# A change to a kernel

A Trainium2 kernel in raw Bass. Each change is traced through the code before it is run; then its result is given, and at the end why.

## The inputs

From the reference program:

~~~python
D_MODEL = 1024
BATCH = 1
SEQ = 512
DEPTH = 1
N_META = 16
GRID_W = 64
NA_WIN_ROWS = 8
NA_WIN_COLS = 16
NA_HEADS = 8
NA_HEAD_DIM = 64
NA_WIDTH = NA_HEADS * NA_HEAD_DIM
GLA_HEADS = 4
GLA_DK = 64
GLA_DV = 128
GLA_KW = GLA_HEADS * GLA_DK
GLA_VW = GLA_HEADS * GLA_DV
GLA_GATE_RANK = 16
GLA_GATE_TAU = 16.0
GLA_CHUNK = 64
MIX_WIDTH = NA_WIDTH + GLA_VW
IN_COLS = 3 * NA_WIDTH + 2 * GLA_KW + 2 * GLA_VW + 2 * GLA_GATE_RANK
D_FF = 2816
CONV_W = 3
RMS_EPS = 1e-6
N_HEADS = 8
HEAD_DIM = 64
ATTN_WIDTH = N_HEADS * HEAD_DIM
IDX_HEADS = 8
IDX_DIM = 64
TOPK_MAX = 256
Q_BLOCK = 128
CONV_CH = 512
CONV_WIDTH = 31
D_FF_2 = -(-8 * D_MODEL // (3 * 256)) * 256
N_MOD = 6
EPS = 1e-6
_drawn_inputs = setup_inputs
def setup_inputs(seed=0):
    out = dict(first_inputs(seed))
    for name, value in second_inputs(seed + 1).items():
        if name != "x":
            out[name + "_2"] = value
    return out
def setup_inputs(seed=0):
    import zlib
    import numpy as np
    out = dict(_drawn_inputs(seed))
    spreads = {}
    factors = {'ffn_conv_b': 3.201,
     'norm_mix_g_2': 8.0,
     'b_dw_2': 23.913,
     'conv_ln_g_2': 37.753,
     'conv_ln_b_2': 39.032,
     'norm_ffn_g_2': 8.0,
     'b_ada_2': 4.335,
     'norm_final_g_2': 7.697}
    for name, (base, spread) in spreads.items():
        noise = np.random.default_rng([zlib.crc32(name.encode()), seed]).standard_normal(out[name].shape)
        drawn = base * np.exp(spread * noise) if base else spread * noise
        out[name] = __import__('jax').numpy.asarray(drawn.astype(out[name].dtype))
    for name, factor in factors.items():
        out[name] = (out[name] * factor).astype(out[name].dtype)
    return out
~~~

## The kernel

This version passes the check below. Parts that the changes do not touch are left out, as marked.

~~~python
import numpy as np
import concourse.bass as bass
from concourse import mybir
from contextlib import ExitStack
F32 = mybir.dt.float32
F32R = mybir.dt.float32r
I32 = mybir.dt.int32
ALU = mybir.AluOpType
ACT = mybir.ActivationFunctionType
AX = mybir.AxisListType
P = 128
D = 1024
KD = D // P
SEQ = 512
META = 16
T = META + SEQ
EPS = 1e-6
GRID_W, GRID_R = 64, 8
# ... lines 19 to 31 left out
RING = 3
BLK = 8
ADA_RING = 4
# ... lines 35 to 48 left out
U0 = {}
_at = 0
for _n, _w in UNITS:
    U0[_n] = _at
    _at += _w
NUNIT = _at
T0 = {}
_at = 0
for _n, _w in UNITS:
    T0[_n] = _at
# ... lines 59 to 66 left out
def build(nc, wstream, ada, hT, vecs, consts, masks, scanm, bias, up, out):
    ctx = ExitStack()
    with ctx:
        def sb(name, shape, at, dt=F32):
            return nc.alloc_sbuf_tensor_at(name, shape, dt, offset=at)
# ... lines 72 to 79 left out
        uhi = sb("uhi", [P, KD, T], at, F32R); at += KD * T * 4
        ulo = sb("ulo", [P, KD, T], at, F32R); at += KD * T * 4
        raw = sb("raw", [P, RING, BLK * P], at); at += RING * BLK * P * 4
        whi = sb("whi", [P, RING, BLK * P], at, F32R); at += RING * BLK * P * 4
        wlo = sb("wlo", [P, RING, BLK * P], at, F32R); at += RING * BLK * P * 4
        vec = sb("vec", [P, NVEC], at); at += -(-4 * NVEC // 64) * 64
        ident = sb("ident", [P, P], at); at += 512
# ... lines 87 to 90 left out
        def arena(offset):
            return A0 + offset
# ... lines 93 to 101 left out
        rinv = small[:, 96:104]
        ssn = small[:, 104:105]
        rstdn = small[:, 105:106]
        top8 = small[:, 112:120]
        row_sum = small[:, 120:136].rearrange("p (b h) -> p b h", b=2)
        o = 0
# ... lines 108 to 113 stand in the diff
        KEND = o
        kend = sb("kend", [P, 4, T], arena(o)); o += 8448
        QDEC = o
        qdec = sb("qdec", [P, 4, T], arena(o)); o += 8448
        KINV = o
        kinv = sb("kinv", [P, 4, T], arena(o)); o += 8448
# ... lines 120 to 122 left out
        TX = o
# ... lines 124 to 136 left out
        S = sb("S", [P, 2, NCHUNK, 2, DV], U_AT + 10240)
# ... lines 138 to 143 left out
        vT = sb("vT", [P, 4, T], arena(TX))
# ... lines 145 to 171 left out
        q2 = sb("q2_", [P, 4, SEQ], arena(20992))
        k2 = sb("k2_", [P, 4, SEQ], arena(29184))
        qi2 = sb("qi2_", [P, 4, SEQ], arena(37376))
        ki2 = sb("ki2_", [P, SEQ], arena(45568))
        v2 = sb("v2_", [P, 4, 512], arena(47616))
# ... lines 177 to 179 left out
        wi2 = sb("wi2_", [P, 4, 8], arena(55808))
# ... lines 181 to 184 left out
        pt2 = sb("pt2", [P, 2, SEQ], arena(83072))
        otok2 = sb("otok2", [P, 512], arena(87168))
        sq4 = sb("sq4", [P, 2, T], arena(76928))
        ub4 = sb("ub4", [P, 2, T], arena(81152))
        rstd4 = sb("rstd4", [P, T], arena(85376))
        dtab = sb("dtab", [P, 896], arena(89216))
# ... lines 191 to 196 stand in the diff
        G = ctx.enter_context(nc.psum_tensor("G", [P, 2, 2, 512], F32))
        B4 = ctx.enter_context(nc.psum_tensor("B4", [P, 4, 512], F32))
        def norm_halves(W):
            return (1, W) if W <= 512 else (2, W // 2)
        ROWS4 = [(0, META + SEQ // 2), (META + SEQ // 2, SEQ // 2)]
# ... lines 202 to 209 left out
        def _(sp):
# ... lines 211 to 219 left out
            for n in range(RING):
                load_unit(n, n, None)
            sp.dma_start(ident[:, :], consts[:, 0:P]).then_inc(s["ident_in"], 16)
# ... lines 223 to 228 left out
            with sp.Fori(1, NUNIT // RING) as i:
                for r in range(RING):
                    load_unit(RING * i + r, r, RING * i + r - (RING - 1))
            for n in range(NUNIT // RING * RING, NUNIT):
                load_unit(n, n % RING, n - (RING - 1))
# ... lines 234 to 238 left out
        def _(pool):
            pool.memset(one_col[:, :], 1.0).then_inc(s["one_col"], 1)
            pool.wait_ge(s["one_col"], 1)
            def split_unit(n, i, arrived):
                pool.wait_ge(s[f"unit_in{i}"], arrived)
                pool.tensor_tensor(whi[:, i, :], raw[:, i, :], one_col[:, 0:1].broadcast_to([P, BLK * P]),
                                   ALU.mult).then_inc(s["unit_hi"], 1)
                pool.wait_ge(s["unit_hi"], n + 1)
                pool.tensor_tensor(wlo[:, i, :], raw[:, i, :], whi[:, i, :].bitcast(F32), ALU.subtract)\
                    .then_inc(s["unit_split"], 1)
            for n in range(RING):
                split_unit(n, n, 16)
            with pool.Fori(1, NUNIT // RING) as i:
                for r in range(RING):
                    pool.wait_ge(s["unit_used"], RING * i + r - (RING - 1))
                    split_unit(RING * i + r, r, 16 * i + 16)
            for n in range(NUNIT // RING * RING, NUNIT):
                pool.wait_ge(s["unit_used"], n - (RING - 1))
                split_unit(n, n % RING, 16 * (n // RING) + 16)
        @block.tensor
        def _(pe):
            def sums(norm):
                r, W = NORMS[norm]
                nh, hw = norm_halves(W)
                for k in range(KD):
                    pe.wait_ge(s["sq_done"], KD * r + k + 1)
                    for x in range(nh):
                        last = pe.matmul(B4[:, x, 0:hw], ones[:, :], scratch(norm)[0][:, k % 2, x * hw:(x + 1) * hw],
# ... lines 267 to 270 left out
            def unit_ready(n):
                pe.wait_ge(s["unit_split"], n + 1)
            def tile_free(t, at_least=2):
                pe.wait_ge(s["evac_done"], t - 1)
            def product(dst, slot, blocks, hi, lo, off, W, first=True, last=True, ready=None, halves=None):
                nh, hw = norm_halves(W)
                halves = halves or [(x * hw, hw) for x in range(nh)]
                for i, (b, k) in enumerate(blocks):
                    if ready:
                        ready(k)
                    for j, (w, u) in enumerate(((whi, hi), (whi, lo), (wlo, hi))):
                        for x, (x0, xw) in enumerate(halves):
                            ins = pe.matmul(dst[:, x, 0:xw], w[:, slot, b * P:(b + 1) * P],
                                            u[:, k, off + x0:off + x0 + xw],
                                            start=(first and i == 0 and j == 0),
                                            stop=(last and i == len(blocks) - 1 and j == 2))
                return ins
            def fm_tile(n, t, off=0, W=T, group=None, halves=None):
                unit_ready(n)
                if t >= 2:
                    tile_free(t)
# ... lines 292 to 306 stand in the diff
                for i in range(dict(UNITS)[name]):
                    fm_tile(U0[name] + i, T0[name] + i, group="mix_pre" if name == "z" else None)
            pe.wait_ge(s["up_in"], 16)
            pe.wait_ge(s["evac_done"], T0["z"] + 1)
            def gate_logits(j):
                if j >= 2:
                    pe.wait_ge(s["gate_x"], j - 1)
                for x in range(2):
                    last = pe.matmul(B4[:, 2 * (j % 2) + x, 0:T // 2], upt[:, j * P:(j + 1) * P],
                                     zT[:, x * (T // 2):(x + 1) * (T // 2)], start=True, stop=True)
# ... lines 317 to 353 stand in the diff
                    bank = 2 * (i % 2) + d
                    if i >= 2:
                        pe.wait_ge(s["state_done"], 4 * (i - 1))
                    else:
                        pe.wait_ge(s["by_token_done"], 10)
                    for hh in range(GLA_H):
                        hp, par = hh // 2, hh % 2
                        last = pe.matmul(B4[par * DK:(par + 1) * DK, bank, hp * DV:(hp + 1) * DV],
                                         kendT[p0:p0 + n, tile, (2 * d + hp) * P + par * DK:(2 * d + hp) * P + (par + 1) * DK],
                                         vgl[p0:p0 + n, tile, hh * DV:(hh + 1) * DV], start=True, stop=True)
                    last.then_inc(s["ds_ps"], 1)
            pe.wait_ge(s["state_done"], 4 * (NCHUNK - 1))
            for i in range(5):
                n, t0 = (P, META + P * i) if i < 4 else (META, 0)
                if i >= 2:
                    pe.wait_ge(s["amat_done"], i - 1)
                for par in range(2):
                    bank = 2 * (i % 2) + par
                    for d in range(2):
                        for hp in range(2):
                            last = pe.matmul(B4[0:n, bank, (2 * d + hp) * P:(2 * d + hp) * P + n],
                                             kinv[par * DK:(par + 1) * DK, 2 * d + hp, t0:t0 + n],
                                             qdec[par * DK:(par + 1) * DK, 2 * d + hp, t0:t0 + n],
# ... lines 377 to 381 left out
                if i == 0:
                    pe.wait_ge(s["evac_done"], T0["g_gl"] + 4)
                chunks = (2 * i + 1, 2 * i + 2) if i < 4 else (0,)
                for par in range(2):
                    for hp in range(2):
                        hh = 2 * hp + par
                        pe.matmul(G[:, i % 2, par, hp * P:hp * P + n], vgl[0:n, i, hh * DV:(hh + 1) * DV],
                                  Amat[0:n, i % 2, (2 * par + hp) * P:(2 * par + hp) * P + n],
                                  start=True, stop=False)
                        for x, c in enumerate(chunks):
# ... lines 392 to 408 left out
            def na_scores(st):
# ... lines 410 to 413 left out
                for par in range(2):
                    bank = 2 * (st % 2) + par
# ... lines 416 to 483 left out
            for i in range(8):
                fm_tile(U0["w_o"] + i, T0["w_o"] + i, FT0, FT, group="mix" if i == 0 else None)
            sums("mix_post")
            sums("ffn_pre")
            def ffn_pair(name, p, x, group=None, W=FT):
                for half in range(2):
                    n = U0[name] + 2 * p + half
                    t = T0[name] + 2 * p + half
                    pe.wait_ge(s["unit_split"], n + 1)
                    pe.wait_ge(s["evac_done"], t - 1)
                    product(G[:, (T0[name] + half) % 2], (U0[name] + 2 * x + half) % RING, [(k, k) for k in range(KD)],
                            uhi, ulo, 0, W,
                            ready=(lambda k: split_ready(group, k)) if group and half == 0 else None)\
                        .then_inc(s["unit_used"], 1)
# ... lines 498 to 503 left out
            def ffn_out(name):
                pe.wait_ge(s["ylow_done"], JF * (1 if name == "ffn_out" else 2))
                with pe.Fori(0, KD // 2) as i:
                    for r in range(2):
                        for x in range(3):
                            pe.wait_ge(s["unit_split"], 6 * i + (U0[name] + 3 * r + x + 1))
                            if x == 0:
                                pe.wait_ge(s["evac_done"], 2 * i + (T0[name] + r - 1))
                            ks = range(BLK * x, min(BLK * (x + 1), JF))
                            product(G[:, (T0[name] + r) % 2], (U0[name] + 3 * r + x) % RING,
                                    [(k - BLK * x, k) for k in ks], yhi, ylo, 0, SEQ, first=(x == 0), last=(x == 2))\
                                .then_inc(s["unit_used"], 1)
# ... lines 516 to 520 left out
            for m in range(NMOD * KD):
                last = pe.matmul(B4[:, 3, m:m + 1], ada_acc[:, m * P:(m + 1) * P], ones[:, 0:1], start=True, stop=True)
            last.then_inc(s["mod_ps"], 1)
            sums("mix2")
            for i in range(8):
                fm_tile(U0["u2"] + i, T0["u2"] + i, 0, SEQ, group="mix2" if i == 0 else None)
# ... lines 527 to 566 stand in the diff
                par = hh % 2
                if q >= 2:
                    pe.wait_ge(s["s2_read"], q - 1)
                elif q == 0:
                    pe.wait_ge(s["ln_read"], 1)
                    pe.wait_ge(s["lnv_read"], 1)
                pe.matmul(B4[:, q % 2, 0:P * (b + 1)], q2[par * 64:(par + 1) * 64, hh // 2, P * b:P * (b + 1)],
                          k2[par * 64:(par + 1) * 64, hh // 2, 0:P * (b + 1)], start=True, stop=True)\
                    .then_inc(s["s2_ps"], 1)
            def transposes2(q):
# ... lines 577 to 580 left out
                for c in range(b + 1):
                    last = pe.transpose(G[:, q % 2, 1, c * P:(c + 1) * P], S2[:, q % 3, c * P:(c + 1) * P], ident[:, :])
                last.then_inc(s["t2_ps"], 1)
            def values2(q):
# ... lines 585 to 588 left out
                for c in range(b + 1):
                    last = pe.matmul(B4[:, 2 + b % 2, hh * 64:(hh + 1) * 64], pt2[:, q % 2, c * P:(c + 1) * P],
                                     v2[:, c, hh * 64:(hh + 1) * 64], start=(c == 0), stop=(c == b))
                last.then_inc(s["o2_ps"], 1)
            def turn2(b):
                pe.wait_ge(s["otok2_done"], b + 1)
                for f in range(4):
                    last = pe.transpose(B4[:, 2 + b % 2, f * P:(f + 1) * P], otok2[:, f * P:(f + 1) * P], ident[:, :])
                last.then_inc(s["turned2"], 1)
            for q in range(37):
                if q < 32:
                    scores2(q)
                    if q % 4 == 1:
                        gate_tile("gb2", q // 4)
# ... lines 603 to 608 left out
            for i in range(8):
                n, hi, lo = U0["proj2"] + i, (ah, ch)[i % 2], (al, cl)[i % 2]
                unit_ready(n)
                if i == 0:
                    pe.wait_ge(s["al_done"], 16)
                    pe.wait_ge(s["evac_done"], T0["proj2"])
                if i == 1:
                    pe.wait_ge(s["cl_done"], 4)
                for ct in range(2):
                    t = T0["proj2"] + 2 * i + ct
                    pe.wait_ge(s["evac_done"], t - 3)
                    last = product(G[:, t % 2, (t // 2) % 2:(t // 2) % 2 + 1], n % RING, [(4 * ct + k, k) for k in range(4)],
                                   hi, lo, 0, SEQ)
                last.then_inc(s["unit_used"], 1)
            for i in range(8):
# ... lines 624 to 626 left out
                if i < 2:
                    pe.wait_ge(s["evac_done"], T0["out2"])
                product(G[:, t % 2], n % RING, [(k, k) for k in range(KD)], mh, ml, 0, SEQ,
                        ready=(lambda k: pe.wait_ge(s["ml_done"], k + 1)) if i == 0 else None)\
                    .then_inc(s["unit_used"], 1)
# ... lines 632 to 636 left out
        def _(act):
            def squares(norm, src, ready):
                r, W = NORMS[norm]
                for k in range(KD):
# ... lines 641 to 643 left out
                    act.activation(scratch(norm)[0][:, k % 2, 0:W], src(k), ACT.Square).then_inc(s["sq_done"], 1)
            def root(norm):
# ... lines 646 to 649 left out
                act.activation(rstd[:, 0:W].rearrange("p (x w) -> p x w", x=nh), B4[:, 0:nh, 0:hw], ACT.Ln,
                               bias=v("eps"), scale=1.0 / D).then_inc(s["ln_done"], 1)
                act.wait_ge(s["ln_done"], r + 1)
                act.activation(rstd[:, 0:W], rstd[:, 0:W], ACT.Exp, scale=-0.5).then_inc(s["rstd_done"], 1)
            def high(group, norm, off, shift=None):
                W = NORMS[norm][1]
                for k in range(KD):
                    act.wait_ge(s["u_done"], KD * {"mix_pre": 0, "ffn_pre": 1, "mix2": 2, "ffn2": 3}[norm] + k + 1)
                    if shift is None:
                        ins = act.activation(uhi[:, k, off:off + W], scratch(norm)[1][:, k % 2, 0:W], ACT.Copy)
                    else:
                        ins = act.activation(uhi[:, k, off:off + W], scratch(norm)[1][:, k % 2, 0:W], ACT.Identity,
                                             bias=shift(k))
                    ins.then_inc(s["uhi_done"], 1)
            def tile_ready(n):
                act.wait_ge(s["unit_used"], n + 1)
            def evac(name, i, dst, func=ACT.Copy, rows=P, W=T, **kw):
                n, t = U0[name] + i, T0[name] + i
                nh, hw = norm_halves(W)
                tile_ready(n)
                act.activation(dst.rearrange("p (x w) -> p x w", x=nh), G[0:rows, t % 2, 0:nh, 0:hw], func, **kw)\
                    .then_inc(s["evac_done"], 1)
# ... lines 672 to 678 left out
            evac("z", 0, zT[:, :], rows=32)
            for i in range(2):
                evac("q_gl", i, qgl[:, i, :])
            for i in range(2):
                evac("k_gl", i, kgl[:, i, :])
            def gate(j):
                b = j % 2
                act.wait_ge(s["gate_x"], j + 1)
                act.activation(te[:, b, :], tx[:, b, :], ACT.Abs).then_inc(s["act_step"], 1)
                act.wait_ge(s["act_step"], 2 * j + 1)
                act.activation(te[:, b, :], te[:, b, :], ACT.Exp, scale=-1.0).then_inc(s["act_step"], 1)
# ... lines 690 to 692 left out
                act.activation(te[:, b, :], kend[:, j, :], ACT.Exp, scale=1.0 / 16).then_inc(s["gate_eb"], 1)
                ends = (META - 1, META + CHUNK - 1) if j < 2 else (0, META)
                act.activation(dec[:, j, 0:1], kend[:, j, ends[0]:ends[0] + 1], ACT.Exp, scale=1.0 / 16)
                act.activation(dec[:, j, 1:NCHUNK], kend[:, j, ends[1]:ends[1] + CHUNK * (NCHUNK - 2) + 1:CHUNK], ACT.Exp,
                               scale=1.0 / 16)
                act.wait_ge(s["gate_used"], 2 * j + 1)
# ... lines 699 to 714 stand in the diff
                to = dst[:, META:T].rearrange("p (c r) -> p r c", r=GRID_R)
                act.activation(dst[:, 0:META], G[:, t % 2, 0, 0:META], ACT.Copy)
# ... lines 717 to 729 stand in the diff
                n = P if i < 4 else META
                act.wait_ge(s["by_token_ps"], i + 1)
                act.activation(vna[0:n, i, :], B4[0:n, i % 4, :], ACT.Copy).then_inc(s["by_token_done"], 1)
            for i in range(5):
                n = P if i < 4 else META
                act.wait_ge(s["by_token_ps"], i + 6)
                if i == 0:
                    act.wait_ge(s["unit_used"], U0["g_gl"] + 4)
                act.activation(kendT[0:n, i, :], B4[0:n, (i + 5) % 4, :], ACT.Copy).then_inc(s["by_token_done"], 1)
            for i in range(5):
                n, t0 = (P, META + P * i) if i < 4 else (META, 0)
                act.wait_ge(s["ogl_ps"], i + 1)
                for par in range(2):
                    ins = act.activation(oT[:, par:4:2, t0:t0 + n],
                                         G[:, i % 2, par, 0:2 * P].rearrange("p (a n) -> p a n", a=2)[:, :, 0:n], ACT.Copy)
                ins.then_inc(s["ogl_done"], 1)
            act.wait_ge(s["ogl_done"], 5)
            for hh in range(GLA_H + 1):
# ... lines 748 to 751 left out
                if hh >= 1:
# ... lines 753 to 756 left out
                    act.activation(grs[:, g % 2, :].rearrange("p (x w) -> p x w", x=2), G[:, g % 2, :, 0:T // 2], ACT.Ln,
                                   bias=v("eps"), scale=1.0 / DV).then_inc(s["gln_done"], 1)
                    act.wait_ge(s["gln_done"], g + 1)
                    act.activation(grs[:, g % 2, :], grs[:, g % 2, :], ACT.Exp, scale=-0.5).then_inc(s["grs_done"], 1)
# ... lines 761 to 771 left out
            def na_turned(a, n=P):
                act.wait_ge(s["na_turned"], a + 1)
                for f in range(4):
                    if a < 4:
                        dst = onaT[:, f, META:T].rearrange("p (r c) -> p c r", r=GRID_R)[:, 16 * a:16 * a + 16, :]
                        src = G[:, 1, a % 2, f * P:(f + 1) * P].rearrange("p (c r) -> p c r", r=GRID_R)
                    else:
                        dst, src = onaT[:, f, 0:META], G[:, 1, 0, f * P:f * P + n]
                    ins = act.activation(dst, src, ACT.Copy, scale=v("na_gain", f))
                ins.then_inc(s["na_evac"], 1)
            def na_root(a, n=P):
# ... lines 783 to 785 left out
                act.activation(rstdn[0:n], ssn[0:n], ACT.Ln, bias=vec[0:n, VCOL["eps"]:VCOL["eps"] + 1],
                               scale=1.0 / 512).then_inc(s["na_ln"], 1)
                act.wait_ge(s["na_ln"], a + 1)
                act.activation(rstdn[0:n], rstdn[0:n], ACT.Exp, scale=-0.5).then_inc(s["na_rstd"], 1)
            def na_pt_evac(st):
# ... lines 791 to 795 left out
                act.activation(pt[0:META, st % 2, 0, 384:512], G[0:META, 0, 0, 384:512], ACT.Copy).then_inc(s["na_pt0"], 1)
# ... lines 797 to 808 left out
            act.activation(pt[0:META, 0, 0, 0:P], B4[0:META, 2, 0:P], ACT.Copy).then_inc(s["meta_pt"], 1)
            na_root(4, META)
            na_turned(4, META)
            for k in range(KD):
                if k < 4:
                    src = onaT[:, k, :]
                else:
                    act.wait_ge(s["ogl_out"], k - 3)
                    src = oT[:, k - 4, :]
                if k == 0:
                    act.wait_ge(s["na_evac"], 5)
                act.activation(uhi[:, k, :], src, ACT.Copy).then_inc(s["uhi_done"], 1)
# ... lines 821 to 823 left out
            squares("mix_post", lambda k: m1[:, k, :], lambda k: act.wait_ge(s["evac_done"], T0["w_o"] + k + 1))
# ... lines 825 to 828 left out
            def ffn_evac(name, p, x, half, dst, func=ACT.Copy, W=FT):
                act.wait_ge(s["unit_used"], U0[name] + 2 * p + (half + 1))
                nh, hw = norm_halves(W)
                act.activation(dst.rearrange("p (x w) -> p x w", x=nh), G[:, (T0[name] + half) % 2, 0:nh, 0:hw], func)\
                    .then_inc(s["evac_done"], 1)
# ... lines 834 to 843 left out
            def ffn_high(p, x, before):
                act.wait_ge(s["yf_done"], p + (before + 1))
                act.wait_ge(s["yf_done"], 1)
                act.activation(yhi[:, bass.ds(p, 1), :].rearrange("p a n -> p (a n)"), yf[:, x, :], ACT.Copy)\
# ... lines 848 to 853 left out
            for c in range(KD):
# ... lines 855 to 859 left out
                act.wait_ge(s["unit_used"], U0["ffn_out"] + 3 * c + 3)
                act.activation(m2[:, c, :], G[:, t % 2, 0, :], ACT.Copy).then_inc(s["evac_done"], 1)
            squares("ffn_post", lambda k: m2[:, k, :], lambda k: act.wait_ge(s["evac_done"], T0["ffn_out"] + k + 1))
            root("ffn_post")
            act.wait_ge(s["mod_ps"], 1)
            act.activation(mod, B4[:, 3, 0:NMOD * KD], ACT.Copy).then_inc(s["mod_done"], 1)
# ... lines 866 to 871 left out
            for j in range(4):
                evac("u2", 2 * j, z2[:, j, CONV_W - 1:CONV_W - 1 + SEQ], W=SEQ)
                if j >= 2:
                    act.wait_ge(s["z_done"], j - 1)
                evac("u2", 2 * j + 1, sgm[:, j % 2, :], ACT.Sigmoid, W=SEQ)
# ... lines 877 to 897 stand in the diff
                act.wait_ge(s["idx_ps"], e + 1)
                if e >= 2:
                    act.wait_ge(s["idx_acc"], e - 1)
# ... lines 901 to 913 stand in the diff
            act.activation(lnr[:, :], lnr[:, :], ACT.Exp, scale=-0.5).then_inc(s["lnr_done"], 1)
            for j in range(4):
                act.wait_ge(s["lnx_done"], j + 1)
                if j >= 2:
                    act.wait_ge(s["cl_done"], j - 1)
# ... lines 919 to 925 stand in the diff
            def exp2(q):
                b, hh = q // 8, q % 8
                act.wait_ge(s["nmx2"], q + 1)
                if hh == 0 and b >= 2:
                    act.wait_ge(s["rinv2"], b - 1)
                act.activation(S2[:, q % 3, 0:P * (b + 1)], S2[:, q % 3, 0:P * (b + 1)], ACT.Exp,
                               bias=nmx[:, q % 3:q % 3 + 1], accum_out=row_sum[:, b % 2, hh:hh + 1]).then_inc(s["p2_done"], 1)
            def pt2_evac(q):
# ... lines 934 to 937 left out
                act.activation(pt2[:, q % 2, 0:P * (b + 1)], G[:, q % 2, 1, 0:P * (b + 1)], ACT.Copy)\
                    .then_inc(s["pt2_done"], 1)
            for q in range(37):
                if q < 32 and q % 4 == 1:
# ... lines 942 to 944 left out
                    evac("gb2", i, sgb[i // 4][:, i % 4, :], W=SEQ)
# ... lines 946 to 949 left out
                if q >= 12 and q % 8 == 4:
                    b = q // 8 - 1
                    act.wait_ge(s["turned2"], b + 1)
                    for f in range(4):
                        act.activation(ah[:, f, P * b:P * (b + 1)], B4[:, 2 + b % 2, f * P:(f + 1) * P], ACT.Copy)\
                            .then_inc(s["ah_done"], 1)
            act.wait_ge(s["evac_done"], T0["gb2"] + 8)
            for half in sgb:
                act.activation(half[:, :, :], half[:, :, :], ACT.Sigmoid).then_inc(s["sgb_done"], 1)
            for i in range(4):
                for br in range(2):
                    tile_ready(U0["proj2"] + 2 * i + br)
                    if i >= 1:
                        act.wait_ge(s["ml_done"], 2 * i)
                    for ct in range(2):
                        t = T0["proj2"] + 4 * i + 2 * br + ct
                        act.activation(yab[:, 2 * br + ct, :], G[:, t % 2, (t // 2) % 2, :], ACT.Copy)\
                            .then_inc(s["evac_done"], 1)
                for ct in range(2):
                    c = 2 * i + ct
                    act.wait_ge(s["mrg_done"], c + 1)
                    act.activation(mh[:, c, :], yab[:, ct, :], ACT.Copy).then_inc(s["mh_done"], 1)
            def residual_tiles(name, per, scale, before, rt):
                for c in range(KD):
                    t = T0[name] + c
                    act.wait_ge(s["unit_used"], U0[name] + per * (c + 1))
                    if c >= 2:
                        act.wait_ge(s["h_done"], before + c - 1)
                    act.activation(rt[:, c % 2, :], G[:, t % 2, 0, :], ACT.Copy, scale=scale(c)).then_inc(s["evac_done"], 1)
# ... lines 979 to 997 left out
        def _(dve):
            step = [0]
            def link(ins):
                step[0] += 1
                ins.then_inc(s["dve_step"], 1)
                dve.wait_ge(s["dve_step"], step[0])
            def normalise(norm, group, off, hoff, gain, shift=None):
# ... lines 1005 to 1008 left out
                for k in range(KD + 1):
# ... lines 1010 to 1014 left out
                    if k >= 1:
                        q = k - 1
                        dve.wait_ge(s["uhi_done"], base + q + 1)
                        if shift is None:
                            ins = dve.tensor_tensor(ulo[:, q, off:off + W], ub[:, q % 2, 0:W],
                                                    uhi[:, q, off:off + W].bitcast(F32), ALU.subtract)
                        else:
                            ins = dve.scalar_tensor_tensor(ulo[:, q, off:off + W], ub[:, q % 2, 0:W], shift(q),
                                                           uhi[:, q, off:off + W].bitcast(F32), ALU.add, ALU.subtract)
                        ins.then_inc(s["ulo_done"], 1)
# ... lines 1025 to 1036 left out
            for j in range(4):
                b, hp, fwd = j % 2, j % 2, j < 2
                dve.wait_ge(s["gate_ps"], j + 1)
                dve.tensor_scalar(tx[:, b, :].rearrange("p (x w) -> p x w", x=2), B4[:, 2 * b:2 * b + 2, 0:T // 2],
                                  v("gate_bias", j), None, ALU.add).then_inc(s["gate_x"], 1)
# ... lines 1042 to 1046 left out
                if j == 0:
                    dve.wait_ge(s["evac_done"], T0["k_gl"] + 2)
# ... lines 1049 to 1061 left out
                dve.tensor_tensor(kend[:, j, :], kgl[:, hp, :], tx[:, b, :], ALU.mult).then_inc(s["kend_done"], 1)
            dve.wait_ge(s["unit_used"], U0["g_gl"] + 4)
# ... lines 1064 to 1091 left out
            dve.wait_ge(s["evac_done"], T0["g_gl"] + 4)
# ... lines 1093 to 1099 left out
            def na_soft(st):
# ... lines 1101 to 1104 left out
                bank = 2 * (st % 2)
# ... lines 1106 to 1163 left out
            for k in range(KD):
                dve.wait_ge(s["uhi_done"], KD * SPLITS["mix"] + k + 1)
                src = onaT[:, k, :] if k < 4 else oT[:, k - 4, :]
                dve.tensor_tensor(ulo[:, k, :], src, uhi[:, k, :].bitcast(F32), ALU.subtract).then_inc(s["ulo_done"], 1)
# ... lines 1168 to 1171 left out
            def conv3(p, x, half, early):
                src, dst = ((av, tv), (ag, tg))[half]
                w = lambda k: vec[:, bass.ds(VCOL["cw"] + 44 * k + half + 2 * p, 1)]
                taps = [src[:, x, META - FT0 - 1 + k:META - FT0 - 1 + k + SEQ] for k in range(3)]
                dve.wait_ge(s["evac_done"], 2 * p + (T0["ffn_in"] + half + 1))
# ... lines 1177 to 1204 left out
            for m in range(NMOD * KD):
# ... lines 1206 to 1208 left out
                if k == 0:
                    ins = dve.tensor_scalar(acc, ada_in[:, m % ADA_RING, :], csilu[:, k:k + 1], None, ALU.mult)
                else:
                    dve.wait_ge(s["ada_used"], m - NMOD + 1)
                    ins = dve.scalar_tensor_tensor(acc, ada_in[:, m % ADA_RING, :], csilu[:, k:k + 1], acc,
                                                   ALU.mult, ALU.add)
                ins.then_inc(s["ada_used"], 1)
# ... lines 1216 to 1223 left out
            for j in range(4):
                dve.wait_ge(s["evac_done"], T0["u2"] + 2 * j + 2)
# ... lines 1226 to 1237 left out
            for j in range(4):
                k = CONV_W - 1
                dve.wait_ge(s["tap_done"], 4 * k + (j - 3))
                dve.scalar_tensor_tensor(cacc[:, j, :], z2[:, j, k:k + SEQ], v("w_dw", 4 * k + j), cacc[:, j, :],
                                         ALU.mult, ALU.add).then_inc(s["conv31_done"], 1)
# ... lines 1243 to 1249 stand in the diff
                    dve.wait_ge(s["relu_done"], e + 1)
                    r = sgm[:, e % 2, 0:P * (b + 1)]
                    w = wi2[:, b, j:j + 1]
                    if j == 0:
                        ins = dve.tensor_scalar(scx(b), r, w, None, ALU.mult)
                    else:
                        ins = dve.scalar_tensor_tensor(scx(b), r, w, scx(b), ALU.mult, ALU.add)
                    ins.then_inc(s["idx_acc"], 1)
# ... lines 1258 to 1260 left out
            for j in range(4):
                dve.scalar_tensor_tensor(cacc[:, j, :], B4[:, 0, :], -1.0 / CONV_CH, cacc[:, j, :], ALU.mult, ALU.add)\
# ... lines 1263 to 1285 left out
            def soft2(q):
# ... lines 1287 to 1294 left out
                dve.scalar_tensor_tensor(x, B4[:, q % 2, 0:W], 64 ** -0.5, x, ALU.mult, ALU.add).then_inc(s["s2_read"], 1)
# ... lines 1296 to 1320 left out
            for i in range(4):
                dve.wait_ge(s["evac_done"], T0["proj2"] + 4 * (i + 1))
# ... lines 1323 to 1333 left out
            def add_residual(name, rt):
                for c in range(KD):
                    dve.wait_ge(s["evac_done"], T0[name] + c + 1)
# ... lines 1337 to 1339 left out
            def ffn2_dve(p, x):
                dve.wait_ge(s["evac_done"], 2 * p + (T0["ffn_in2"] + 2))
# ... lines 1342 to 1352 left out
def _columns(w, cols):
    cols = list(cols)
# ... lines 1355 to 1370 left out
def layout(x):
# ... lines 1372 to 1380 left out
    q2, k2, v2, qi, ki, wi, u2, ga, gb = np.cumsum([0, 512, 512, 512, 512, 64, 8, 1024, 1024])
# ... lines 1382 to 1406 left out
    ident = np.eye(P, dtype=np.float32)
# ... lines 1408 to 1410 left out
        lo, W = na_window(a)
# ... lines 1412 to 1446 left out
~~~

## The check

Each version is built for the chip and then run in the instruction-level simulator with its race detector on. The run must end, and the outputs must be finite and agree with the reference within bounds. A version can fail by a data race, a semaphore race, a deadlock, NaN or inf, wrong values, a read of memory that it has not written, or a refusal by the build. The simulator fills memory that was never written with NaN and refuses most reads of bytes that still belong to an earlier tile. The race detector takes semaphore waits and drains, with what follows from them, as order. Queue order serves between TensorE's matmuls and transposes, except in the row-tile case below; on another engine it does not order a compute instruction's write after an earlier compute instruction's read, whatever the distance. It also counts as data races, when nothing orders them, two engines on one PSUM bank and 32-partition quadrant, reads included; two matmuls from different row tiles of one tiling mode into one bank and quadrant; and two Pool instructions in which different Q7 cores both read or both write the same 16 partitions, the cores being counted from each operand's start partition. A wait on an engine's compute instruction covers its earlier compute instructions. Most reads of SBUF or PSUM bytes last written under another tensor's name are refused, padding included.

## Change 1, to the kernel above

~~~diff
--- before.py
+++ after.py
@@ -108,6 +108,7 @@
         qna = sb("qna", [P, 4, T], arena(o)); o += 8448
         kna = sb("kna", [P, 4, T], arena(o)); o += 8448
         vna = sb("vna", [P, 5, 512], arena(o)); o += 10240
+        vglT = sb("vglT", [P, 4, T], arena(o - 10240))
         vgl = sb("vgl", [P, 5, 512], arena(o)); o += 10240
         sg = sb("sg", [P, 4, T], arena(o)); o += 8448
         biasn = sb("biasn", [P, NA_H, 48 * 8], arena(o)); o += 12288
@@ -191,6 +192,8 @@
         caus = sb("caus", [P, P], arena(92800))
         ah = sb("ah", [P, 4, SEQ], arena(93312), F32R)
         al = sb("al", [P, 4, SEQ], arena(101504), F32R)
+        v2T = sb("v2T", [P, 4, SEQ], arena(93312))
+        wi2T = sb("wi2T", [8, SEQ], arena(101504))
         lnt = sb("lnt", [P, 2, SEQ], arena(109696))
         lnr = sb("lnr", [P, SEQ], arena(113792))
         res = sb("res", [P, KD, SEQ], U_AT)
@@ -292,15 +295,6 @@
                 product(G[:, t % 2], n % RING, [(k, k) for k in range(KD)], uhi, ulo, off, W,
                         ready=(lambda k: split_ready(group, k)) if group else None, halves=halves)\
                     .then_inc(s["unit_used"], 1)
-            def tm_tile(n, t, places, cols=P):
-                unit_ready(n)
-                tile_free(t)
-                for dst, tok in places:
-                    for k in range(KD):
-                        for j, (w, u) in enumerate(((whi, uhi), (whi, ulo), (wlo, uhi))):
-                            ins = pe.matmul(dst, tok(u, k), w[:, n % RING, k * P:k * P + cols],
-                                            start=(k == 0 and j == 0), stop=(k == KD - 1 and j == 2))
-                ins.then_inc(s["unit_used"], 1)
             pe.wait_ge(s["ones_in"], 16)
             sums("mix_pre")
             for name in ("z", "q_gl", "k_gl"):
@@ -317,37 +311,39 @@
                 last.then_inc(s["gate_ps"], 1)
             gate_logits(0)
             gate_logits(1)
-            def natural(t):
-                return [(G[:, t % 2, 0, i * P:(i + 1) * P],
-                         lambda u, k, i=i: u[:, k, META + i * P:META + (i + 1) * P]) for i in range(4)] \
-                    + [(G[0:META, t % 2, 1, 0:P], lambda u, k: u[:, k, 0:META])]
-            for i in range(4):
-                tm_tile(U0["v_gl"] + i, T0["v_gl"] + i, natural(T0["v_gl"] + i))
+            def by_token(sig, src, i, bank):
+                n, t0 = (P, META + P * i) if i < 4 else (META, 0)
+                for f in range(4):
+                    last = pe.transpose(B4[0:n, bank, f * P:(f + 1) * P], src[:, f, t0:t0 + n], ident[:, :])
+                last.then_inc(s[sig], 1)
+            for i in range(4):
+                fm_tile(U0["v_gl"] + i, T0["v_gl"] + i)
                 if i < 2:
                     gate_logits(i + 2)
-            for name in ("q_na", "k_na", "v_na"):
-                for i in range(4):
-                    fm_tile(U0[name] + i, T0[name] + i, halves=ROWS4)
+            for i in range(4):
+                fm_tile(U0["q_na"] + i, T0["q_na"] + i, halves=ROWS4)
+            pe.wait_ge(s["gate_x"], 4)
+            pe.wait_ge(s["ident_in"], 16)
+            for i in range(4):
+                fm_tile(U0["k_na"] + i, T0["k_na"] + i, halves=ROWS4)
+                by_token("vgl_ps", vglT, i, i)
+            for i in range(4):
+                fm_tile(U0["v_na"] + i, T0["v_na"] + i, halves=ROWS4)
+                if i == 0:
+                    pe.wait_ge(s["vgl_done"], 1)
+                    by_token("vgl_ps", vglT, 4, 0)
             for i in range(4):
                 fm_tile(U0["g_gl"] + i, T0["g_gl"] + i)
-            pe.wait_ge(s["ident_in"], 16)
             pe.wait_ge(s["evac_done"], T0["v_na"] + 4)
             for i in range(5):
-                n, t0 = (P, META + P * i) if i < 4 else (META, 0)
+                pe.wait_ge(s["vgl_done"], 5)
                 if i >= 4:
                     pe.wait_ge(s["by_token_done"], i - 3)
-                for f in range(4):
-                    last = pe.transpose(B4[0:n, i % 4, f * P:(f + 1) * P], vT[:, f, t0:t0 + n], ident[:, :])
-                last.then_inc(s["by_token_ps"], 1)
-            for j in range(4):
-                pe.wait_ge(s["kend_done"], j + 1)
+                by_token("by_token_ps", vT, i, i % 4)
+            pe.wait_ge(s["kend_done"], 4)
             for i in range(5):
-                n, t0 = (P, META + P * i) if i < 4 else (META, 0)
                 pe.wait_ge(s["by_token_done"], i + 2)
-                for j in range(4):
-                    last = pe.transpose(B4[0:n, (i + 5) % 4, j * P:(j + 1) * P], kend[:, j, t0:t0 + n], ident[:, :])
-                last.then_inc(s["by_token_ps"], 1)
-            pe.wait_ge(s["evac_done"], T0["v_gl"] + 4)
+                by_token("by_token_ps", kend, i, (i + 5) % 4)
             for i in range(NCHUNK - 1):
                 for d, c in ((0, i), (1, NCHUNK - 1 - i)):
                     tile, p0, n, _t = chunk_place(c)
@@ -527,40 +523,45 @@
             for i in range(4):
                 fm_tile(U0["qi2"] + i, T0["qi2"] + i, 0, SEQ)
             fm_tile(U0["ki2"], T0["ki2"], 0, SEQ)
-            def blocks(t, cols=P):
-                return [(G[:, t % 2, 0, i * P:i * P + cols], lambda u, k, i=i: u[:, k, i * P:(i + 1) * P])
-                        for i in range(4)]
-            tm_tile(U0["wi2"], T0["wi2"], blocks(T0["wi2"], 8), 8)
-            for name in ("q2", "k2"):
+            fm_tile(U0["wi2"], T0["wi2"], 0, SEQ)
+            for name in ("q2", "k2", "v2"):
                 for i in range(4):
                     fm_tile(U0[name] + i, T0[name] + i, 0, SEQ)
-            for i in range(4):
-                tm_tile(U0["v2"] + i, T0["v2"] + i, blocks(T0["v2"] + i))
+                    if name == "q2" and i == 1:
+                        for f in range(4):
+                            last = pe.transpose(B4[:, 0, 8 * f:8 * f + 8], wi2T[:, f * P:(f + 1) * P], ident[0:8, 0:8])
+                        last.then_inc(s["wi2_ps"], 1)
             def gate_tile(name, i):
                 fm_tile(U0[name] + i, T0[name] + i, 0, SEQ)
+            gate_tile("ga2", 0)
+            pe.wait_ge(s["wi2_done"], 1)
+            for i in range(4):
+                for f in range(4):
+                    last = pe.transpose(B4[:, i, f * P:(f + 1) * P], v2T[:, f, i * P:(i + 1) * P], ident[:, :])
+                last.then_inc(s["v2_ps"], 1)
             for e in range(24):
                 b, j = 1 + e // 8, e % 8
                 par = j % 2
-                if e == 0:
-                    pe.wait_ge(s["evac_done"], T0["wi2"] + 1)
-                if e >= 4:
+                if e < 4:
+                    pe.wait_ge(s["v2_done"], e + 1)
+                else:
                     pe.wait_ge(s["relu_done"], e - 3)
                 pe.matmul(B4[:, e % 4, 0:P * (b + 1)], qi2[par * 64:(par + 1) * 64, j // 2, P * b:P * (b + 1)],
                           ki2[par * 64:(par + 1) * 64, 0:P * (b + 1)], start=True, stop=True)\
                     .then_inc(s["idx_ps"], 1)
                 if e % 6 == 5:
-                    gate_tile("ga2", e // 6)
+                    gate_tile("ga2", e // 6 + 1)
             pe.wait_ge(s["relu_done"], 24)
             for j in range(4):
                 pe.wait_ge(s["conv31_done"], j + 1)
                 last = pe.matmul(B4[:, 0, :], ones[:, :], cacc[:, j, :], start=(j == 0), stop=(j == 3))
             last.then_inc(s["ln_ps"], 1)
-            gate_tile("ga2", 4)
+            gate_tile("ga2", 5)
             for j in range(4):
                 pe.wait_ge(s["lnsq_done"], j + 1)
                 last = pe.matmul(B4[:, 1, :], ones[:, :], lnt[:, j % 2, :], start=(j == 0), stop=(j == 3))
                 last.then_inc(s["lnsq_used"], 1)
-            for i in range(5, 8):
+            for i in range(6, 8):
                 gate_tile("ga2", i)
             def scores2(q):
                 b, hh = q // 8, q % 8
@@ -699,16 +700,9 @@
                 act.activation(te[:, b, :], kend[:, j, :], ACT.Exp, scale=-1.0 / 16).then_inc(s["gate_eb"], 1)
                 act.wait_ge(s["gate_b"], 2 * j + 2)
                 act.activation(tx[:, b, :], tx[:, b, :], ACT.Exp, scale=1.0 / 16).then_inc(s["gate_ed"], 1)
-            def evac_tokens(name, i, dst):
-                t = T0[name] + i
-                tile_ready(U0[name] + i)
-                act.activation(dst[:, 0:4, i * P:(i + 1) * P],
-                               G[:, t % 2, 0, :].rearrange("p (a n) -> p a n", a=4), ACT.Copy)
-                act.activation(dst[0:META, 4, i * P:(i + 1) * P], G[0:META, t % 2, 1, 0:P], ACT.Copy)\
-                    .then_inc(s["evac_done"], 1)
             for i in range(4):
                 gate(i)
-                evac_tokens("v_gl", i, vgl)
+                evac("v_gl", i, vglT[:, i, :])
             def evac_columns(name, i, dst):
                 t = T0[name] + i
                 tile_ready(U0[name] + i)
@@ -717,13 +711,20 @@
                 act.activation(to[:, 0:4, :], G[:, t % 2, 0, META:META + 256].rearrange("p (r c) -> p r c", r=4), ACT.Copy)
                 act.activation(to[:, 4:8, :], G[:, t % 2, 1, 0:256].rearrange("p (r c) -> p r c", r=4), ACT.Copy)\
                     .then_inc(s["evac_done"], 1)
+            def vgl_evac(i):
+                n = P if i < 4 else META
+                act.wait_ge(s["vgl_ps"], i + 1)
+                act.activation(vgl[0:n, i, :], B4[0:n, i % 4, :], ACT.Copy).then_inc(s["vgl_done"], 1)
             for i in range(4):
                 evac_columns("q_na", i, qna[:, i, :])
             for i in range(4):
                 evac_columns("k_na", i, kna[:, i, :])
+                vgl_evac(i)
             act.wait_ge(s["kend_done"], 4)
             for i in range(4):
                 evac_columns("v_na", i, vT[:, i, :])
+                if i == 0:
+                    vgl_evac(4)
             for i in range(4):
                 evac("g_gl", i, sg[:, i, :], ACT.Silu)
             for i in range(5):
@@ -877,21 +878,23 @@
             for i in range(4):
                 evac("qi2", i, qi2[:, i, :], W=SEQ)
             evac("ki2", 0, ki2[:, :], W=SEQ)
-            t = T0["wi2"]
-            tile_ready(U0["wi2"])
-            act.activation(wi2[:, :, :], G[:, t % 2, 0, :].rearrange("p (a n) -> p a n", a=4)[:, :, 0:8], ACT.Copy,
-                           scale=8 ** -0.5).then_inc(s["evac_done"], 1)
+            evac("wi2", 0, wi2T[:, :], rows=8, W=SEQ)
             for i in range(4):
                 evac("q2", i, q2[:, i, :], W=SEQ)
+                if i == 1:
+                    act.wait_ge(s["wi2_ps"], 1)
+                    act.activation(wi2[:, :, :], B4[:, 0, 0:32].rearrange("p (a n) -> p a n", a=4), ACT.Copy,
+                                   scale=8 ** -0.5).then_inc(s["wi2_done"], 1)
             for i in range(4):
                 evac("k2", i, k2[:, i, :], W=SEQ)
             for i in range(4):
-                t = T0["v2"] + i
-                tile_ready(U0["v2"] + i)
-                act.activation(v2[:, :, i * P:(i + 1) * P], G[:, t % 2, 0, :].rearrange("p (a n) -> p a n", a=4), ACT.Copy)\
-                    .then_inc(s["evac_done"], 1)
+                evac("v2", i, v2T[:, i, :], W=SEQ)
             def gate_evac(i):
                 evac("ga2", i, sga[:, i, :], W=SEQ)
+            gate_evac(0)
+            for i in range(4):
+                act.wait_ge(s["v2_ps"], i + 1)
+                act.activation(v2[:, i, :], B4[:, i, :], ACT.Copy).then_inc(s["v2_done"], 1)
             act.wait_ge(s["z_done"], 4)
             for e in range(24):
                 b = 1 + e // 8
@@ -901,13 +904,13 @@
                 act.activation(sgm[:, e % 2, 0:P * (b + 1)], B4[:, e % 4, 0:P * (b + 1)], ACT.Relu, scale=64 ** -0.5)\
                     .then_inc(s["relu_done"], 1)
                 if e % 6 == 5:
-                    gate_evac(e // 6)
+                    gate_evac(e // 6 + 1)
             for j in range(4):
                 act.wait_ge(s["lnc_done"], j + 1)
                 if j >= 2:
                     act.wait_ge(s["lnsq_used"], j - 1)
                 act.activation(lnt[:, j % 2, :], cacc[:, j, :], ACT.Square).then_inc(s["lnsq_done"], 1)
-            gate_evac(4)
+            gate_evac(5)
             act.wait_ge(s["lnsq_used"], 4)
             act.activation(lnr[:, :], B4[:, 1, :], ACT.Ln, bias=v("eps"), scale=1.0 / CONV_CH).then_inc(s["lnv_read"], 1)
             act.wait_ge(s["lnv_read"], 1)
@@ -919,7 +922,7 @@
                 act.activation(lnt[:, j % 2, :], cacc[:, j, :], ACT.Silu, bias=v("ln_b", j)).then_inc(s["silu_done"], 1)
                 act.wait_ge(s["silu_done"], j + 1)
                 act.activation(ch[:, j, :], lnt[:, j % 2, :], ACT.Copy).then_inc(s["ch_done"], 1)
-            for i in range(5, 8):
+            for i in range(6, 8):
                 gate_evac(i)
             act.wait_ge(s["evac_done"], T0["ga2"] + 8)
             act.activation(sga[:, :, :], sga[:, :, :], ACT.Sigmoid).then_inc(s["sga_done"], 1)
@@ -1243,7 +1246,7 @@
             def scx(b):
                 first = (0, 0, 256, 640)[b]
                 return scb[:, first:first + P * (b + 1)]
-            dve.wait_ge(s["evac_done"], T0["wi2"] + 1)
+            dve.wait_ge(s["wi2_done"], 1)
             e = 0
             for b in range(1, 4):
                 for j in range(8):
~~~

### Trace

1. Inventory, in diff order.
- `vglT` [P,4,528] is added at `arena(o - 10240)`, over `vna`.
- `v2T` is added at 93312, over `ah`. `wi2T` [8,512] is added at 101504, over `al`.
- `tm_tile` is removed.
- PE, first mixer: v_gl becomes `fm_tile`. `by_token` transposes vglT into B4 banks 0..3, then bank 0 (`vgl_ps`, `vgl_done`). The vT and kend transposes go through the same helper, and the `evac_done >= T0["v_gl"] + 4` wait goes.
- PE, second mixer: wi2 and v2 become `fm_tile`. wi2T is transposed into B4 bank 0 (`wi2_ps`), and v2T into banks 0..3 (`v2_ps`). ga2 tile 0 moves ahead of the index scores, and the other ga2 indices shift by one.
- ACT: `evac_tokens` goes, `vgl_evac` comes, and wi2 and v2 are evacuated twice each (`wi2_done`, `v2_done`). The gate_evac indices shift.
- DVE waits on `wi2_done`.

2. Overlay of vglT. It needs 4*528*4 = 8448 bytes inside vna's 10240. Could vna be written while PE still reads vglT? ACT writes `vna` after its own `vgl_evac(4)`, which waits `vgl_ps >= 5`. That increment sits on the last vglT transpose, and a wait covers earlier instructions on that engine. No vna write precedes the vglT reads, so the name holds.

3. Orientation. In `tm_tile` the weight block was the moving operand, with contraction rows on partitions and output columns free. The same block as stationary gives features on partitions and tokens free. Transposing f gives B4[token, f*P + feature], and vgl columns f*P.. match the old `i*P:(i+1)*P`. The transposes are fp32 into fp32 PSUM, with a 128x128 `ident`, as the surviving vT transposes are. Values agree.

4. Is all of vglT written before `by_token("vgl_ps", vglT, 0, 0)`? The `fm_tile` for k_na 0 runs `tile_free(t)`, that is `evac_done >= t-1`. With t = T0["k_na"], this covers tiles through T0["k_na"]-2, which is q_na 2. All four v_gl tiles precede that. `ident_in >= 16` is waited just above.

5. B4 banks in the first mixer. Gate logits used banks 0..3, and DVE reads them before `gate_x`; `pe.wait_ge(s["gate_x"], 4)` closes that. Token tile 4 reuses bank 0 after `vgl_done >= 1`, the evacuation of bank 0. The vT transposes wait `vgl_done >= 5`, so all banks are read out. kend tile 0 writes bank 1 with `by_token_done >= 2` (vna tile 1 read). kend tile 3 writes bank 0 with >= 5, and tile 4 writes bank 1 with >= 6 (kendT tile 0 read). Each holds.

6. Progress in the first mixer. After the k_na 0 evacuation ACT waits `vgl_ps >= 1`. PE issues those transposes right after k_na 0's product, needing only earlier evacuations. At v_na, `by_token(4)` needs `vgl_done >= 1`, already produced during k_na. v_na 2 needs v_na 0 evacuated, which ACT does before it waits `vgl_ps >= 5`. There is no cycle.

7. The removed wait `evac_done >= T0["v_gl"] + 4` guarded vgl for the state products. `vgl_done >= 5` now guards it. The partial tile writes 16 rows, and chunk 0's reads use `0:n` with META rows.

8. wi2. `fm_tile(..., 0, SEQ)` fills one bank, and `evac(..., rows=8, W=SEQ)` reads G[0:8], giving [8,1,512] on both sides. The stationary block takes all 128 columns; `raw` is multiplied over its full BLK*P, so the bytes exist. PE reads wi2T after q2 1, whose `tile_free` demands `evac_done >= T0["q2"]`. That covers tile T0["q2"]-1, which is wi2. The transpose is [8,128] with ident[0:8,0:8] to [128,8], and `(a n)` with a=4 gives token block and head as before. Bank 0 was last read by the mix2 root, which feeds the u chain behind `split_ready`. Closed. ACT's `wi2_ps` wait comes after its q2 1 evacuation, and PE needs only wi2's evacuation, so it progresses.

9. v2: the same question, is v2T complete when PE transposes it? ACT writes it through
`evac("v2", i, v2T[:, i, :], W=SEQ)`,
so tile 3 raises evac_done to T0["v2"]+4. The ACT order is v2 0..3, then `gate_evac(0)`, so T0["ga2"] = T0["v2"]+4 by the one counter. PE runs `gate_tile("ga2", 0)`, whose `tile_free(t)` waits `evac_done >= T0["ga2"] - 1 = T0["v2"] + 3`. That covers v2 tiles 0, 1 and 2 only.

10. Does anything else order tile 3? PE's next line is `pe.wait_ge(s["wi2_done"], 1)`, an increment made by ACT after q2 1, six evacuations before v2 3. `unit_ready` waits `unit_split`, from Pool, which waits `unit_in` and `unit_used`, neither tied to ACT's evacuation of v2 tile 3. Then `pe.transpose(B4[:, i, ...], v2T[:, f, i * P:(i + 1) * P], ident)` with f = 3 reads v2T[:, 3, 0:128]. With x as T0["v2"], x+3 is known and x+4 is needed. The first explicit wait that would cover it is in the next ga2 tile, at e = 5 (`evac_done >= T0["ga2"]`), after all v2 transposes; the `v2_done` waits likewise follow them. So ACT's write of v2T[:, 3, :] and PE's read are unordered. The wi2 read sat one tile later in its sequence and was covered; this one is not.

11. Would it be a stale read instead? ga2 tile 0 puts 24 matmuls of 512 columns between v2 3's product and the transposes. At about 216 ns each that is over 5 µs, while an ACTIVATE of 512 columns takes about 0.7 µs by the Trainium skill's ScalarE activation LUT page. The bytes are likely in place when read, so values survive, but elapsed time is no order.

12. Remaining places. v2 PSUM: banks 0..3, bank 0 free by `wi2_done`; index score e writes bank e after `v2_done >= e+1`. The ga2 indices are 0, then 1..4 at e = 5, 11, 17, 23, then 5, then 6 and 7, alike on PE and ACT. `ah` is written from q = 12 on, long after `v2_ps`. The place of `sga`, and whatever earlier held 93312..103552, are in left-out lines. DVE's `wi2_done` wait is later than the old one, so stronger.

13. Weighing. The first mixer closes everywhere that is printed. The second leaves one access, v2T feature tile 3, with no semaphore between ScalarE's write and TensorE's read, one count short on every schedule. The detector should report a data race there; a stale read is the less likely face of the same gap.

Verdict before the run: it fails with a data race (chance of passing: 5 in 100).

### Result

The version failed with a data race.

~~~text
RaceCondition: Single-core race (core 0)
READ(v2T_141) without proper synchronization with prior op WRITE(v2T_141) which is Activation instruction #484, but this READ is only synchronized with Activation instructions through #483.
Prior Instruction I-7284 : ACT Activation wait:S[unit_used]>=127 out=[dt.float32@v2T_141_set+1536:[[2048, 128], [1, 512]]] in=[dt.float32@G_set:[[2048, 128], [1, 512]], 0, 1, 0] func=ActivationFunctionType.Copy  update:S[evac_done]++1
Current Instruction I-4528 :  PE Matmult out=[dt.float32@B4_set+384:[[2048, 128], [1, 128]]] in=[dt.float32@ident_56_set:[[128, 128], [1, 128]], dt.float32@v2T_141_set+1536:[[2048, 128], [1, 128]]] start_tensor_calc=True stop_tensor_calc=True is_transpose=True tile_size=(128, 128) tile_position=(0, 0)  update:S[v2_ps]++1
~~~

## Trying a fix

Step 9 of the trace found this fault. The WRITE is ACT #484, which fills `v2T` feature tile 3 (offset +1536) and increments `evac_done`; the PE READ at +1536 is synchronized only through #483. The wait must require `evac_done >= T0["v2"] + 4`.

~~~diff
--- before.py
+++ after.py
@@ -536,4 +536,5 @@
             gate_tile("ga2", 0)
             pe.wait_ge(s["wi2_done"], 1)
+            pe.wait_ge(s["evac_done"], T0["v2"] + 4)
             for i in range(4):
                 for f in range(4):
~~~

The added count includes the evacuation of the last v2 feature tile, so all sixteen v2T transposes follow ACT's four writes. ACT reaches that count without needing any v2 transpose, so no wait cycle arises. Other printed transposes have complete waits. The remaining risk is a second fault hidden by this one, above all the unprinted place of `sga`, which `gate_evac(0)` now writes before the `z_done` wait. That is the smaller weight. Chance of passing: 86 in 100.

The patched version passed the check.

The run confirms that this wait cures the fault and that none of the risks in the forecast failed the check, that of `sga`, a guess at left-out lines, included; the patched version was not run on a chip. TensorE may no longer start the first token block's transposes of features 0 to 2 while ScalarE still evacuates the last v2 tile. Waiting just before the first f = 3 transpose would also order the accesses and keep that overlap (not run).

## Why change 1 failed

The deciding rule, that unsynchronised accesses by two engines to the same memory are a real hazard, is in the Trainium skill's architecture overview. In the earlier kernel `v2` was evacuated straight from `G` and no `v2T` existed, so TensorE had no early read of it. A chip therefore has the same gap, although ga2 tile 0's 24 matmuls make a stale read unlikely on an ordinary run (not run).

The trace in hindsight. The forecast was right, by the real cause. Steps 9 and 10 decided it, and #483 against #484 confirms the count.

Step 10, "six evacuations before v2 3": nine lie between, q2 2 and 3, k2 0 to 3 and v2 0 to 2.

Step 10, "The first explicit wait that would cover it is in the next ga2 tile, at e = 5": `v2_done >= 1` at e = 0 covers it sooner, still after the transposes.

Step 9 inferred from the ScalarE order that ga2 directly follows v2; `UNITS` is left out, but the message agrees. Step 12's doubts about the place of `sga` and the earlier holders of 93312..103552 are settled only for the simulator, by the patched version. Step 11's "about 0.7 µs" is the figure with a pointer bias; this copy has immediate scale and bias, so the same page gives about 0.6 µs (186 ns + 0.833*512 ns). Step 11's stale read was not run.

To carry over. When a product is evacuated to a staging buffer that TensorE then transposes, compare the evacuation count waited for with the last tile read; a double-buffered `tile_free(t)` of the next tile leaves the newest evacuation uncovered.
